# A change to a kernel

A Trainium2 kernel in Tile. Each change is traced through the code before it is run; then its result is given, and at the end why.

## The inputs

From the reference program:

~~~python
D_MODEL = 1024
BATCH = 1
SEQ = 256
DEPTH = 2
N_META = 16
GRID_W = 64
HEAD_DIM = 64
EPS = 1e-6
SSD_HEADS = 4
SSD_HEAD_DIM = 64
SSD_INNER = SSD_HEADS * SSD_HEAD_DIM
SSD_GROUPS = 2
SSD_STATE = 128
SSD_CONV = 5
SSD_CHUNK = 128
SSD_CONV_DIM = SSD_INNER + 2 * SSD_GROUPS * SSD_STATE
GLA_HEADS = 4
GLA_DK = 32
GLA_DV = 64
GLA_KEY = GLA_HEADS * GLA_DK
GLA_VAL = GLA_HEADS * GLA_DV
GLA_GATE_RANK = 16
GLA_GATE_NORM = 16.0
GLA_CHUNK = 64
SWA_Q_HEADS = 4
SWA_KV_HEADS = 2
WINDOW = 128
ATT_BLOCK = 128
G2_Q_HEADS = 4
G2_KV_HEADS = 2
ROPE_THETA = 10000.0
REL_BUCKETS = 32
REL_MAX_DIST = 128
MIX_WIDTH = SSD_INNER + GLA_VAL + SWA_Q_HEADS * HEAD_DIM + G2_Q_HEADS * HEAD_DIM
FFN_DENSE = 2816
N_EXPERTS = 8
TOP_K = 2
FFN_EXPERT = 3584
IN_WIDTH = sum(IN_SIZES)
kernel_name = 'hybrid_parallel_heads_encoder'
~~~

The reference program's inputs, by name, type and shape:

~~~text
x: float32 [1, 256, 1024]
meta_tokens: float32 [16, 1024]
rel_bias: float32 [32, 4]
norm_mix_w: float32 [2, 1024]
norm_ffn_w: float32 [2, 1024]
w_in: float32 [2, 1024, 2856]
ssd_conv_w: float32 [2, 5, 768]
ssd_conv_b: float32 [2, 768]
ssd_dt_bias: float32 [2, 2, 4]
ssd_a_log: float32 [2, 2, 4]
ssd_d: float32 [2, 4]
ssd_norm_w: float32 [2, 256]
gla_gate_w2: float32 [2, 2, 16, 128]
gla_gate_b: float32 [2, 2, 128]
gla_norm_w: float32 [2, 64]
swa_sink: float32 [2, 4]
gqa_q_norm_w: float32 [2, 64]
gqa_k_norm_w: float32 [2, 64]
w_out: float32 [2, 1024, 1024]
ffn_w_gate: float32 [1, 1024, 2816]
ffn_w_up: float32 [1, 1024, 2816]
ffn_w_down: float32 [1, 2816, 1024]
moe_router: float32 [1, 1024, 8]
moe_w_gate: float32 [1, 8, 1024, 3584]
moe_w_up: float32 [1, 8, 1024, 3584]
moe_w_down: float32 [1, 8, 3584, 1024]
final_norm_w: float32 [1024]
~~~

## The kernel

This version passes the check below. Parts that the changes do not touch are left out, as marked.

~~~python
from contextlib import ExitStack
import numpy as np
import concourse.bacc as bacc
import concourse.bass as bass
import concourse.tile as tile
from concourse import bass_utils, mybir
F32 = mybir.dt.float32
F32R = mybir.dt.float32r
I32 = mybir.dt.int32
U32 = mybir.dt.uint32
AF = mybir.ActivationFunctionType
ALU = mybir.AluOpType
AX = mybir.AxisListType
PSUM = bass.MemoryType.PSUM
L = 272
NM = 16
S = 256
D = 1024
DC = 8
IN_W = 2856
FFN = 2816
NE = 8
FE = 3584
C = 96
CA = 64
EPS = 1e-6
NEG = -1.0e30
TOK = ((16, 128), (144, 128), (0, 16))
CHUNKS = ((0, 16), (16, 64), (80, 64), (144, 64), (208, 64))
REL0 = 271
RELW = 543
PARW = 136
# ... lines 33 to 35 left out
    def put(name, a):
        a = np.asarray(a, np.float32)
        if a.shape[0] < 128:
            a = np.concatenate([a, np.zeros((128 - a.shape[0], a.shape[1]), np.float32)])
        off[name] = (sum(x.shape[1] for x in c), a.shape[1])
        c.append(a)
# ... lines 42 to 96 left out
def build(tc, A, out, off):
    nc = tc.nc
    ctx = ExitStack()
    V, SC, GP, PE = nc.vector, nc.scalar, nc.gpsimd, nc.tensor
    def mm(o, a, b, start=True, stop=True, skip=False):
        if skip:
            return PE.matmul(o, a, b, start=start, stop=stop, skip_group_check=True)
        return PE.matmul(o, a, b, start=start, stop=stop)
    ps = ctx.enter_context(tc.tile_pool(name='ps', bufs=1, space=PSUM))
    def bank(tag, name, bufs):
        return ps.tile([128, 512], F32, tag=tag, name=name, bufs=bufs)
    pp = lambda n='pp': bank('pp', n, 2)
    mb_ = lambda n='mm': bank('mm', n, 3)
    bm = lambda n='bm': bank('bm', n, 3)
    cg = ctx.enter_context(tc.tile_pool(name='cg', bufs=1))
    lctx = ExitStack()
    hp = ctx.enter_context(tc.tile_pool(name='hp', bufs=1, side='right'))
    hT = hp.tile([128, DC, L], F32, name='hT', tag='hT')
    cp = lctx.enter_context(tc.tile_pool(name='cp', bufs=1, side='right'))
    wa = ctx.enter_context(tc.tile_pool(name='wa', bufs=3))
    dr = ctx.enter_context(tc.tile_pool(name='dr', bufs=1, space=bass.MemoryType.DRAM))
    def wload(pool, src, nk, width):
        t = pool.tile([128, 2048], F32, tag='w', name='w')[:, :nk * width].rearrange('p (k f) -> p k f', k=nk)
        nc.sync.dma_start(t, src.rearrange('(k p) f -> p k f', p=128))
        return t
    def split(hi, lo, src, eng=None):
        a = SC.copy(hi, src)
        return a, (eng or V).tensor_tensor(lo, src, hi.bitcast(F32), op=ALU.subtract)
    def wsplit(pool, w, bufs, size=2048, parts=1, cols=False):
        k, f = w.shape[1], w.shape[2]
        hl = [pool.tile([128, size], F32R, tag=t, name=t, bufs=bufs)[:, :k * f].rearrange('p (k f) -> p k f', k=k)
              for t in ('wh', 'wl')]
        for i in range(parts):
            ks = slice(i * k // parts, (i + 1) * k // parts), slice(0, f)
            if cols:
                ks = slice(0, k), slice(i * f // parts, (i + 1) * f // parts)
            split(*[t[:, ks[0], ks[1]] for t in (*hl, w)])
        return hl
    def mm3(o, a, b, start, stop):
        PE.matmul(o, a[0], b[0], start=start, stop=False)
        PE.matmul(o, a[0], b[1], start=False, stop=False)
        PE.matmul(o, a[1], b[0], start=False, stop=stop)
    ident = cg.tile([128, 128], F32, name='ident')
    cst = cp.tile([128, A['cst'].shape[1] - 128], F32, name='cst')
    def K(name):
        o, w = off[name]
        return cst[:, o - 128:o - 128 + w]
    bias = [cp.tile([128, 4, L], F32, name=f'bias{j}') for j in range(2)]
    bias4 = cp.tile([128, L], F32, name='bias4')
    par = cp.tile([128, PARW], F32, name='par')
# ... lines 147 to 151 left out
    w2p = cp.tile([64, 2, 2, 128], F32, name='w2p')
    selH = cp.tile([8, 4], F32R, name='selH')
    selP = cp.tile([8, 128], F32R, name='selP')
    ones = cg.tile([128, 128], F32, name='ones')
    nhalf = cg.tile([128, 24], F32, name='nhalf')
    az = [cp.tile([128, 2, 4, 128], F32, name=f'az{d}') for d in range(2)]
    azm = [cp.tile([16, 4, 16], F32, name=f'azm{d}') for d in range(2)]
    rsx = cg.tile([128, 3], F32, name='rsx')
    msx = cg.tile([128, 3], F32, name='msx')
    def col(i):
        return colsP[:, i:i + 1]
    def pow_rs(s_, o_, scale, eps):
        V.tensor_scalar(o_, s_, scale, eps, op0=ALU.mult, op1=ALU.add)
        return GP.tensor_tensor(o_, o_, nhalf[:o_.shape[0], :o_.shape[1]], op=ALU.pow)
    UNITS = ((1024, 136), (1800, 128), (1160, 128), (1288, 256), (256, 256), (512, 256), (768, 256), (0, 256),
             (1544, 256), (2344, 256), (2600, 256), (1832, 256), (2088, 256))
    def load_win(l, us):
        if l == 1 or len(us) > 3:
            us = [UNITS[i] for i in (0, 1, 2, 3, 9, 10, 4, 5, 6, 11, 12, 8, 7)][13 - len(us):]
        return {f0: wload(wa, A['w_in'][l, :, f0:f0 + w], DC, w) for f0, w in us}
# ... lines 172 to 174 left out
    wx = fctx.enter_context(tc.tile_pool(name='wx', bufs=1, side='right', reuse_waits='tile'))
    sctx = ExitStack()
    st = sctx.enter_context(tc.tile_pool(name='st', bufs=1, side='right', reuse_waits='tile'))
    SP = nc.sync
    relb = st.tile([32, 4], F32, name='relb')
    oh = st.tile([32, RELW], F32, name='oh')
    fb = st.tile([4, RELW], F32, name='fb')
# ... lines 182 to 197 left out
    def pair_wx(n):
        return wx.tile([128, DC, L], F32R, name=n, tag=n)
# ... lines 200 to 202 left out
    for c in range(DC):
# ... lines 204 to 206 left out
        sq = st.tile([128, L], F32, name='sq0', bufs=4)
# ... lines 208 to 216 left out
    scr0 = dr.tile([4, RELW], F32, name='scr0')
    scr = dr.tile([128, 4 * RELW], F32, name='scr')
# ... lines 219 to 227 left out
    def late_setup(st):
        V.tensor_copy(selH, K('sel8')[:8])
        V.tensor_copy(selP, w2p[0:8, 0, 0, :])
        mskd = st.tile([128, 4 * L], F32, name='mskd', tag='P', bufs=3)[:, :3 * L]
# ... lines 232 to 243 left out
    def bcast_rs(dst, rs_cols):
        for (o, n), r in zip(TOK, rs_cols):
            mm(dst[:, o:o + n], r.to_broadcast([n, 128]), ident[:n, :n])
    class Stats:
        def __init__(self, pool, eng):
            self.pool, self.eng = pool, eng
            self.acc = pool.tile([128, L], F32, name='sqa', tag='gq')
        def add(self, src, c):
            if c == 0:
                SC.activation(self.acc, src, AF.Square)
                return
            sq = self.pool.tile([128, L], F32, name='sq', tag='ca', bufs=2)
            SC.activation(sq, src, AF.Square)
            self.eng.tensor_tensor(self.acc, self.acc, sq, op=ALU.add)
        def rs(self, bk=mb_):
            b = bk('stat')
            V.memset(rsx, 1.0)
            with tc.manual_schedule(engines={mybir.EngineType.PE}):
                for i, (o, n) in enumerate(TOK):
                    mm(b[:n, i:i + 1], self.acc[:, o:o + n], ones[:, 0:1], start=(i == 0), skip=True)
            V.tensor_scalar(rsx[:, 0:2], b[:, 0:2], 1.0 / D, EPS, op0=ALU.mult, op1=ALU.add)
            V.tensor_scalar(rsx[:16, 2:3], b[:16, 2:3], 1.0 / D, EPS, op0=ALU.mult, op1=ALU.add)
            V.tensor_copy(msx, rsx)
            return GP.tensor_tensor(rsx, rsx, nhalf[:, :3], op=ALU.pow)
    def rs_rows(pool, bk=mb_):
        r = pool.tile([128, L], F32, name='rsBs', tag='rsBs')
        b = bk('rsB')
        bcast_rs(b, [rsx[:n, i:i + 1] for i, (o, n) in enumerate(TOK)])
        SC.copy(r, b[:, :L])
        return r
    def apply_norm(pool, tmp, r, w0):
        uT = [pool.tile([128, DC, L], F32R, name=n, tag=n) for n in ('uTh', 'uTl')]
        b = pp('rsB')
        bcast_rs(b, [r[:n, i:i + 1] for i, (o, n) in enumerate(TOK)])
        for c in range(DC):
            t = tmp.tile([128, L], F32, name='un', tag='ca', bufs=2)
            V.scalar_tensor_tensor(t, hT[:, c, :], col(w0 + c), b[:, :L], op0=ALU.mult, op1=ALU.mult)
            split(uT[0][:, c, :], uT[1][:, c, :], t)
        return uT
    def mixers(l, uT, un, wk, wx, q0, rooted=None):
        rsB = None
        mixT = []
        def put(c, ts, src):
            if not mixT:
                mixT.extend(pair(n, t) if l else wx.tile([128, DC, L], F32R, name=n, tag=t)
                            for n, t in (('mixh', 'uTh'), ('mixl', 'uTl')))
            split(mixT[0][:, c, ts], mixT[1][:, c, ts], src)
        NQ = L - q0
        QT = TOK if q0 == 0 else TOK[:2]
        meta = q0 == 0
        def wcols(f0, fw):
            for a, w in UNITS:
                if a <= f0 and f0 + fw <= a + w:
                    return un[a], f0 - a
            raise ValueError(f0)
        wcnt = [0]
        tg = {'b': bm, 'p': pp, 'm': mb_}
        def gpv(where, i):
            return GP if str(i) in where else V
        def wpair():
            wcnt[0] += 1
            if l == 1 and wcnt[0] % 3 == 1:
                w = wf.tile([128, 2048], F32R, tag='w', name='wx')
            elif l == 0 and wcnt[0] % 4 > 1:
                w = up.tile([128, DC * L], F32R, name='wx', tag=('uTh', 'uTl')[wcnt[0] % 2])
            else:
                w = wo.tile([128, 2048], F32R, tag='w', name='wx')
            return [t.rearrange('p (k f) -> p k f', k=DC) for t in (w[:, 0:1024], w[:, 1024:2048])]
        def proj_mm(hl, name, t0):
            b = pp(name)
            for c in range(DC):
                PE.matmul(b[:, :L - t0], hl[0][:, c, :], uT[0][:, c, t0:], start=(c == 0), stop=False)
                PE.matmul(b[:, :L - t0], hl[0][:, c, :], uT[1][:, c, t0:], start=False, stop=False)
            for c in range(DC):
                PE.matmul(b[:, :L - t0], hl[1][:, c, :], uT[0][:, c, t0:], start=False, stop=(c == DC - 1))
            return b
        def proj(f0, name, t0=0, eng=None):
            t, o = wcols(f0, 128)
            hl = wpair()
            with ExitStack() as after:
                if l == 0 and name in ['gq', 'gk']:
                    after.enter_context(tc.issue_after(un_[0].ins))
                    after.enter_context(tc.issue_after(un_[1].ins))
                split(hl[0], hl[1], t[:, :, o:o + 128], eng)
            return proj_mm(hl, name, t0)
        def evac(dst, b):
            if rsB is None:
                SC.copy(dst, b[:, :L])
            else:
                V.tensor_tensor(dst, b[:, :L], rsB, op=ALU.mult)
        def projv(f0, nblk, dst, bk):
            for i in range(nblk):
                b = proj(f0 + 128 * i, 'v', eng=gpv(('012', '2')[l], (f0 + 128 * i) // 128 % 10))
                t = wk.tile([128, L + 4], F32, name='vT', tag='xp', bufs=2)[:, :L]
# ... lines 338 to 353 left out
        def col_rs(r, b, scale):
            V.memset(r, 1.0)
            for i, (o, n) in enumerate(QT):
                V.tensor_scalar(r[:n, i:i + 1], b[:n, i:i + 1], scale, EPS, op0=ALU.mult, op1=ALU.add)
            GP.tensor_tensor(r, r, nhalf[:, :3], op=ALU.pow)
# ... lines 359 to 365 left out
        dx, dn = (wk.tile([128, L], F32, name=n, tag=n)[:8] for n in ('dx', 'dn'))
        du = wk.tile([8, L], F32, name='du', tag='e', bufs=2)
        dl = wk.tile([8, L], F32, name='dl', tag='e', bufs=2)
        s3 = wk.tile([8, 3, L], F32, name='s3')
        xg, gn = (wk.tile([128, 2 * L], F32, name=n, tag=n).rearrange('p (d t) -> p d t', d=2) for n in ('xg', 'gn'))
# ... lines 371 to 378 left out
        ga = wk.tile([64, L], F32, name='ga', tag='ca', bufs=2)
# ... lines 380 to 388 left out
        V.tensor_scalar(du, dn, 1.0, None, op0=ALU.add)
# ... lines 390 to 400 left out
        gq, gk = (wk.tile([128, L], F32, name=n, tag=n) for n in ('gq', 'gk'))
        gv = wk.tile([128, 768], F32, name='gv', tag='gv').rearrange('p (j f) -> p j f', j=3)
# ... lines 403 to 407 left out
        V.scalar_tensor_tensor(xg, xg, 0.0, gn, op0=ALU.min, op1=ALU.subtract)
        gb = wk.tile([128, 2, L], F32, name='gb')
        V.tensor_tensor_scan(gb[:, 0, :], K('mf'), xg[:, 0, :], 0.0, op0=ALU.mult, op1=ALU.add)
        V.tensor_tensor_scan(gb[:, 1, ::-1], K('mb')[:, ::-1], xg[:, 1, ::-1], 0.0, op0=ALU.mult, op1=ALU.add)
        eb, en = (wk.tile([128, 2 * L], F32, name=n, tag=n).rearrange('p (d t) -> p d t', d=2) for n in ('eb', 'en'))
# ... lines 413 to 426 left out
        s3s = [wk.tile([8, 2, L], F32R, name=n) for n in ('s3h', 's3l')]
        def steps():
            V.scalar_tensor_tensor(du, du, -1.0, dn, op0=ALU.add, op1=ALU.subtract)
            V.scalar_tensor_tensor(dl, dx, 0.0, dl, op0=ALU.max, op1=ALU.add)
            V.tensor_tensor(s3[:, 2, :], dl, du, op=ALU.subtract)
            V.tensor_scalar(dx, s3[:, 2, :], acol[:, l:l + 1], None, op0=ALU.mult)
            onesL = ones[:8, 0:1].to_broadcast([8, L])
            V.tensor_tensor_scan(s3[:, 0, :], onesL, dx, 0.0, op0=ALU.mult, op1=ALU.add)
            V.tensor_tensor_scan(s3[:, 1, ::-1], onesL, dx[:, ::-1], 0.0, op0=ALU.mult, op1=ALU.add)
            for i_ in range(2):
                V.tensor_scalar(s3[:, i_, :], s3[:, i_, :], s3[:, i_, 143:144], K('sgn')[:8, i_:i_ + 1],
                                op0=ALU.subtract, op1=ALU.mult)
            split(s3s[0], s3s[1], s3[:, 0:2, :])
        def silu(*a, **kw):
            with tc.issue_after(last[0].ins):
                last[0] = SC.activation(*a, AF.Silu, **kw)
        xc = wk.tile([128, 6, L], F32, name='xc')
        zT = wk.tile([128, 2, L], F32, name='zT')
        rT = wk.tile([128, 2, L], F32, name='rT')
        qk = wk.tile([128, 3, L], F32, name='qk')
        av = wk.tile([128, 3, 128], F32, name='av')
        sq_ = wk.tile([128, 3, L], F32, name='sqk')
        sv = wk.tile([128, 3, 128], F32, name='sv')
        def conv(i):
            b = proj(256 + 128 * i, 'xbc', eng=gpv(('', '3')[l], i))
            xp = wk.tile([128, L + 4], F32, name='xpad', tag='xp', bufs=2)
# ... lines 453 to 455 left out
            ca = wk.tile([128, L], F32, name='ca', tag='ca', bufs=2)
# ... lines 457 to 464 left out
        def blocks():
            projv(1288, 2, gv, bm)
            yield
            yield from rest_a()
            for i in range(6):
                conv(i)
                if i == 1:
                    steps()
                yield
        def gate(f0, dst, name):
            for i in range(2):
                b = proj(f0 + 128 * i, name, t0=q0, eng=gpv(('01', '1')[l], i))
                d = dst[:, i, q0:]
                if rsB is not None:
                    x = wk.tile([128, L + 4], F32, name='gx', tag='xp', bufs=2)[:, :NQ]
                    V.scalar_tensor_tensor(x, b[:, :NQ], 0.5, rsB[:, q0:], op0=ALU.mult, op1=ALU.mult)
                else:
                    x = wk.tile([128, L + 4], F32, name='gx', tag='xp', bufs=2)[:, :NQ]
# ... lines 483 to 486 left out
        def rest_a():
            for a in range(3):
                b = proj(2344 + 128 * a, 'aq', eng=gpv(('', '0')[l], a))
                SC.copy(qk[:, a, :], b[:, :L])
                yield
            projv(2728, 1, av, bm)
            yield
        def rest_s():
            for a in range(3):
                b = proj(1832 + 128 * a, 'sq')
                if a == 2:
                    evac(sq_[:, a, :], b)
                elif l == 0:
                    V.scalar_tensor_tensor(sq_[:, a, :], b[:, :L], 0.125, rsB, op0=ALU.mult, op1=ALU.mult)
                else:
                    SC.activation(sq_[:, a, :], b[:, :L], AF.Copy, scale=0.125)
                yield
            projv(2216, 1, sv, bm)
            yield
        def exp(o, i, func=AF.Exp, **kw):
            last[1:] = last[1:] or [last[0]]
            with tc.issue_after(last[1].ins):
                return SC.activation(o, i, func, **kw)
        def ssd():
            xk = wk.tile([128, 3, 256], F32, name='xk', tag='xk')
# ... lines 512 to 516 left out
            tk = wk.tile([128, 3, 3, 8], F32, name='tk')
# ... lines 518 to 525 left out
            w8 = wx.tile([128, 4 * L], F32, name='w8', tag='A2')[:, :1024].rearrange('p (a t) -> p a t', a=8)
# ... lines 527 to 531 left out
            Bm = wk.tile([128, 2, 2, 32], F32, name='Bm')
# ... lines 533 to 535 left out
            t4 = wk.tile([128, 6, 4], F32, name='t4')
            m4 = wk.tile([128, 6], F32, name='m4')
# ... lines 538 to 542 left out
            x4 = wk.tile([128, 2 * L], F32, name='x4', tag='xg')[:, :256].rearrange('p (h c) -> p h c', h=4)
# ... lines 544 to 547 left out
            cbs = wx.tile([128, 2, 2, L], F32, name='cbs', tag='A1')
# ... lines 549 to 558 left out
            e4 = wk.tile([128, L], F32, name='e4', tag='gq')
# ... lines 560 to 564 left out
            if meta:
# ... lines 566 to 570 left out
                w4 = wk.tile([128, 2, 16], F32, name='w4')
# ... lines 572 to 584 left out
            if meta:
# ... lines 586 to 591 left out
                em = wk.tile([128, 2, 4, 16], F32, name='em')
# ... lines 593 to 602 left out
            for h in range(4):
# ... lines 604 to 608 left out
                pab = wk.tile([128, 2, 256], F32, name='pab', tag='pab', bufs=2)
                SC.copy(pab, b.rearrange('p (d t) -> p d t', d=2))
                for j in range(2):
# ... lines 612 to 614 left out
                    e = wk.tile([128, L], F32, name='e', tag='e', bufs=2)
                    d1 = wk.tile([128, 128], F32, name='d1', tag='d1', bufs=2)
# ... lines 617 to 655 left out
            ry = wk.tile([128, 3], F32, name='ry')
# ... lines 657 to 666 left out
        def head_stats(srcs, nh, scales, name, bk, raw=False):
            w = 2 * len(srcs)
            b = bk(name)
            for a, s_ in enumerate(srcs):
                sq = wk.tile([128, L], F32, name='sqm', tag='ca', bufs=2)
# ... lines 672 to 674 left out
            r = wk.tile([128, 3, len(srcs), 2], F32, name=name, tag=name)
            toks, eps_ = QT if nh else TOK, {}
            for P_, j0, j1 in ((128, 0, 2), (16, 2, len(toks))):
                if j0 == j1:
                    continue
                for a0, a1, sc_, ep in scales:
                    for i0, i1 in ([(i, i + 1) for i in range(j0, j1)] if raw else [(j0, j1)]):
                        e_ = ep
                        if raw:
                            if i0 == 0:
                                me = wk.tile([128, 3], F32, name='epx', tag='epx', bufs=4)
# ... lines 686 to 694 left out
        def head_bcast(b, r, a, toks):
            for j, (o, n) in enumerate(toks):
                for e in range(2):
                    mm(b[64 * e:64 * e + 64, o:o + n], r[:n, j, a, e:e + 1].to_broadcast([n, 64]), ident[:n, :n])
        def gla():
# ... lines 700 to 705 left out
            kt = wk.tile([128, 2, 3, 128], F32, name='kt', tag='xk')
# ... lines 707 to 715 left out
            qbd = [wx.tile([128, 4, L], F32, name=f'qbd{d}', tag=f'A{d + 1}') for d in range(2)]
# ... lines 717 to 735 left out
            def stc(d, c):
                par = 0 if c == 0 else (c - 1) % 2
                o = (d * 4 + c - d) * 64
                return stp[par][:, o:o + 64]
            sst = wk.tile([128, 640], F32, name='sst', tag='sst').rearrange('p (d c v) -> p d c v', d=2, c=5)
# ... lines 741 to 753 left out
            for j in range(2):
# ... lines 755 to 760 left out
                a = wk.tile([128, 4, 128], F32, name='azs', tag='pab', bufs=2)
# ... lines 762 to 817 left out
        def pt_tile():
            pts[0] += 1
            n = pts[0] % (4, 6)[l]
            if n < (2, 4)[l]:
                t = wk.tile([128, 512], F32, name='PT', tag='PT', bufs=(2, 4)[l])
            else:
                t = wk.tile([128, 2 * L], F32, name='PT', tag=('eb', 'en')[n % 2])[:, :512]
            return t.rearrange('p (h t) -> p h t', h=4)
        def attend(j, bk, q2, kf, v, v4, swa, ch):
            def qkh(h, qs):
                p0 = 64 * (h % 2)
                return q2[p0:p0 + 64, h // 2, qs], kf[(h % 2) ^ (h // 2)][p0:p0 + 64, :]
            b = bk('at')
            if j < 2:
                t0 = TOK[j][0]
                P = wk.tile([128, 4 * L], F32, name='P', tag='P', bufs=3).rearrange('p (h t) -> p h t', h=4)
                nm = wk.tile([128, 4], F32, name='nm', tag='nm', bufs=3)
                den = wk.tile([128, 4], F32, name='den', tag='den', bufs=3)
# ... lines 836 to 857 left out
                Pm = wk.tile([128, 4, 32], F32, name='Pm', tag='Pm', bufs=1)
                GP.tensor_copy(Pm, P[:, :, 0:32])
                yield
                PT = [pt_tile() for _ in range(2)]
                PTm = wk.tile([128, 128], F32, name='PTm', tag='PTm', bufs=2)
# ... lines 863 to 877 left out
                ot = wk.tile([128, 768], F32, name='ot', tag='gv')[:, :256]
# ... lines 879 to 886 left out
            P = wk.tile([128, L], F32, name='P4', tag='P4', bufs=1)
            nm, den = (wk.tile([128, 1], F32, name=n, tag=n, bufs=2) for n in ('nm4', 'den4'))
# ... lines 889 to 912 left out
            PT = pt_tile()
# ... lines 914 to 925 left out
        def rep4(v, name, tag, size):
            b = bm(name)
            mm(b[:, :128], K('r4z')[:16], v[:16, 2, :])
            v4 = wk.tile([128, size], F32, name=name, tag=tag)[:, :256].rearrange('p (h c) -> p h c', h=4)
            V.tensor_tensor(v4.rearrange('p (g r) c -> p g r c', g=2),
                            b[:, :128].rearrange('p (g c) -> p g c', g=2)[:, :, None, :].to_broadcast([128, 2, 2, 64]),
                            K('hsel').rearrange('p (g r) -> p g r', g=2)[:, :, :, None].to_broadcast([128, 2, 2, 64]),
                            op=ALU.mult)
            return v4
        def swapped(k, name, tag):
            b = bm(name)
            mm(b[:, :L], K('swap'), k)
            ks = wk.tile([128, L], F32, name=name, tag=tag)
            V.tensor_copy(ks, b[:, :L])
            return ks
        def gqa():
# ... lines 942 to 945 left out
            for i in range(2):
                rw = wk.tile([128, 128], F32, name=f'rw{i}')
# ... lines 948 to 950 left out
            for a in range(3):
# ... lines 952 to 954 left out
                t2 = wk.tile([128, L], F32, name='t2', tag='ca', bufs=2)
# ... lines 956 to 964 left out
        def swa():
            sv4 = rep4(sv, 'sv4', 'sst', 640)
            ks = swapped(sq_[:, 2, :], 'sks', 'dn')
            yield
            at['s'] = (sq_[:, 0:2, :], (sq_[:, 2, :], ks), sv, sv4, True, 4)
        at = {}
        def late(n, g, *a):
            for _ in range(n):
                yield
            yield from g(*a)
        def stream(j, k, bk):
            while k not in at:
                yield
            yield from attend(j, bk, *at[k])
        def together(*gs):
            live = list(gs)
            while live:
                for g in list(live):
                    try:
                        next(g)
                    except StopIteration:
                        live.remove(g)
        def gla_gate():
            yield from gate(1544, rT, 'gr')
            yield from gla_end()
        def ssd_gate():
            yield from gate(0, zT, 'z')
            yield
# ... lines 993 to 1000 left out
    def w_out(l, mixT, q0, done):
        ready = []
        for i, c0 in enumerate((2, 6, 4, 0)):
            w = wload(wa, A['w_out'][l, 128 * c0:128 * c0 + 256], 2, D)
            for n in range(2):
                t = (wf if l == 1 and (2 * i + n) % 3 == 2 else wo).tile([128, 2048], F32R, tag='w', name='wx')
# ... lines 1007 to 1025 left out
    up = ctx.enter_context(tc.tile_pool(name='up', bufs=1, reuse_waits='tile'))
    wo = ctx.enter_context(tc.tile_pool(name='wo', bufs=2, reuse_waits='tile'))
    def pair(name, tag):
        return up.tile([128, DC * L], F32R, name=name, tag=tag).rearrange('p (c t) -> p c t', c=DC)
    def raw_split(u, h, m, w0):
        SC.activation(u[0][:, m, :], h, AF.Copy, scale=col(w0 + m))
        return V.scalar_tensor_tensor(u[1][:, m, :], h, col(w0 + m), u[0][:, m, :].bitcast(F32), op0=ALU.mult, op1=ALU.subtract)
    with tc.tile_pool(name='wk0', bufs=1, reuse_waits='tile') as wk:
        mixT = mixers(0, uT, win, wk, wx, 0)
    wf = ctx.enter_context(tc.tile_pool(name='wf', bufs=1, reuse_waits='tile'))
    mp = ctx.enter_context(tc.tile_pool(name='mp', bufs=1, reuse_waits='tile'))
    sj = mp.tile([128, 4], F32, name='sj')
    rj = mp.tile([128, 2], F32, name='rj')
    rt = mp.tile([128, DC, NE], F32, name='rt')
    fwc = mp.tile([128, DC], F32, name='fwc')
    cm = mp.tile([128, 392], F32, name='cm')
    iotaC, gt, all1, iota8 = cm[:, 0:128], cm[:, 128:256], cm[:, 256:384], cm[:, 384:392]
    with tc.tile_pool(name='fw', bufs=1, reuse_waits='tile') as fw, \
            tc.tile_pool(name='wb', bufs=2, reuse_waits='tile') as wb:
        stt = Stats(fw, V)
        uT = [pair(n, n) for n in ('uTh', 'uTl')]
        def stat_split(h, m):
            lo = raw_split(uT, h, m, 16)
            if m < 8 - 3:
                stt.add(h, m)
            elif m < 7:
                left.append((h, m))
            else:
                for a in left + [(h, m)]:
                    with tc.issue_after(lo.ins):
                        stt.add(*a)
# ... lines 1057 to 1060 left out
        fp = fctx.enter_context(tc.tile_pool(name='fp', bufs=1, reuse_waits='tile'))
        fcnt, rsB = [0], None
        def fload(*a):
            fcnt[0] += 1
            return wload({'a': wa, 'b': wb}['aaabb'[(fcnt[0] - 1) % 5]], *a)
        scnt = [0]
        def fsplit(w):
            scnt[0] += 1
            k, f = w.shape[1], w.shape[2]
            if scnt[0] % 3 != 2:
                hl = [fw.tile([128, 2048], F32R, tag='fw', name='fw', bufs=4)[:, :k * f].rearrange('p (k f) -> p k f', k=k)
# ... lines 1072 to 1076 left out
            for i in range(2):
                t = wo.tile([128, 2048], F32R, tag='w', name='wx')
# ... lines 1079 to 1083 left out
        ff = [fp.tile([128, 22, L], F32R, name=n) for n in ('ffh', 'ffl')]
        for f0 in range(0, FFN, 256):
# ... lines 1086 to 1088 left out
            for i in range(2):
# ... lines 1090 to 1096 left out
                sg = fp.tile([128, L], F32, name='sg', tag='sg', bufs=2)
# ... lines 1098 to 1107 left out
        for m2 in range(4):
# ... lines 1109 to 1115 left out
            for mi in range(2):
                m = 2 * m2 + mi
                t = fp.tile([128, L], F32, name='sg', tag='sg', bufs=2)
# ... lines 1119 to 1126 left out
    sp = ctx.enter_context(tc.tile_pool(name='sp', bufs=1, reuse_waits='tile'))
    with tc.tile_pool(name='wk1', bufs=1, reuse_waits='tile') as wk:
        mixT = mixers(1, uT, win, wk, wk, 16, rooted)
    def stat_logit(h, m):
        if not lgp:
            lgp.append(bm('lg'))
        with tc.manual_schedule(engines={mybir.EngineType.PE}):
            for j in range(2):
                t0 = TOK[j][0]
                mm(lgp[0][:, NE * j:NE * j + NE], h[:, t0:t0 + 128], rt[:, m, :], start=(m == 0 and j == 0),
                   stop=(m == DC - 1), skip=True)
        n, c = m // 4, m % 4
        if c == 0:
            hrb.extend(bm('hr') for _ in range(2))
        for j in range(2):
            t0 = TOK[j][0]
            PE.transpose(hrb[j][:, 128 * c:128 * c + 128], h[:, t0:t0 + 128], ident)
        if c == 3:
            for j in range(2):
                jk = ep.tile([128, 512], F32, name='jk', tag='jk', bufs=2)
                SC.activation(jk, hrb[j], AF.Square, accum_out=sj[:, 2 * j + n:2 * j + n + 1])
            for j in range(2):
                SC.copy(hr[:, j, 512 * n:512 * n + 512], hrb[j])
            del hrb[:]
    hrb = []
    lctx.close()
    wb = ctx.enter_context(tc.tile_pool(name='wb2', bufs=4, side='right', reuse_waits='tile'))
    mq = ctx.enter_context(tc.tile_pool(name='mq', bufs=1, reuse_waits='tile'))
    ep = ctx.enter_context(tc.tile_pool(name='ep', bufs=1, reuse_waits='tile'))
    hq = ctx.enter_context(tc.tile_pool(name='hq', bufs=1, reuse_waits='tile'))
    hr = hq.tile([128, 2, D], F32, name='hr')
    w_out(1, mixT, 16, stat_logit)
    def rstd_rows(r, ss):
        V.tensor_scalar(r, ss, 1.0 / D, EPS, op0=ALU.mult, op1=ALU.add)
        GP.tensor_tensor(r, r, nhalf[:, :2], op=ALU.pow)
    gat = mq.tile([128, 2, NE], F32, name='gat')
    rk = mq.tile([128, 2, NE], F32, name='rk')
    mxi = mq.tile([128, 1], I32, name='mxi')
    lg = mq.tile([128, 2, NE], F32, name='lg')
    v8 = mq.tile([128, 2, 8], F32, name='v8')
    i8 = mq.tile([128, 2, 8], U32, name='i8')
    f8 = mq.tile([128, 2, 8], F32, name='f8')
    ohs = mq.tile([128, 2, 2, NE], F32, name='ohs')
    sel = mq.tile([128, 2, NE], F32, name='sel')
    gg = mq.tile([128, 2, 2], F32, name='gg')
    mx = mq.tile([128, 1], F32, name='mx')
    rx = mq.tile([128, 2], F32, name='rx')
# ... lines 1174 to 1193 left out
    cnti = mq.tile([128, NE], I32, name='cnti')
    V.tensor_copy(cnti, b2[:, :NE])
    cnt, wdma = [0], []
    wc = ctx.enter_context(tc.tile_pool(name='wc', bufs=6, reuse_waits='tile'))
    slots = {'a': wa, 'b': wb, 'c': wc, 'o': wo}
    wm = A['moe_w']
    nb = FE // 512
    def eslot(k, src, nk):
        if k in 'uU':
            t = up.tile([128, DC * L], F32, name='w', tag='uTl' if k == 'u' else 'uTh')
        elif k == 'h':
            t = hp.tile([128, DC * L], F32, name='w', tag='hT')
        else:
            t = slots[k].tile([128, 2048], F32, name='w', tag='w')
        t = t[:, :2048].rearrange('p (k f) -> p k f', k=nk)
        wdma.append(nc.sync.dma_start(t, src.rearrange('p (k f) -> p k f', k=nk)))
        return t
    def eload(src, nk):
        if early:
            return early.pop(0)
        cnt[0] += 1
        return eslot(order[(cnt[0] - 1) % len(order)], src, nk)
    def gu_units(w, fb):
        return [(w[fb, u], 4) for u in range(4)]
    def dn_units(w, fb):
        return [(w[fb, u], 2) for u in (4, 5)]
    first, order = 'bbbbccccccaaaoouUh', 'bbbbccccccaaaoouU'
    def ahead(slots_, i):
        us = []
        for j in range(i, i + 4):
            e, fb = steps[j]
            us += gu_units(wm[e], fb) + (dn_units(wm[steps[j - 1][0]], steps[j - 1][1]) if j > i else [])
        return [eslot(k, *u) for k, u in zip(slots_, us)]
    steps = [(e, fb) for e in range(NE) for fb in range(nb)]
    early = ahead(first, 0)
    acc = hp.tile([128, DC * L], F32, name='acc', tag='hT')[:, :2 * D].rearrange('p (j f) -> p j f', j=2)
    def more(n, body):
        if n is None:
            return body()
        with tc.If(n > CA):
            body()
    def select(rcol, gcol, rj):
        Gr = ep.tile([128, 2, C], F32, name='Gr')
        for j in range(2):
            V.tensor_scalar(Gr[:, j], iotaC[:, :C], rcol[j], rj[:, j:j + 1], op0=ALU.is_equal, op1=ALU.mult)
        G2 = ep.tile([128, 2, 2, CA], F32, name='G2')
        G4 = ep.tile([128, 2, 4, 32], F32, name='G4')
        for j in range(2):
            for t, a, n in ((G2, 0, 2), (G4, CA, 4)):
                V.tensor_scalar(t[:, j], iotaC[:, None, a:a + 128 // n].to_broadcast([128, n, 128 // n]), rcol[j], gcol[j],
                                op0=ALU.is_equal, op1=ALU.mult)
        return G2.rearrange('p j a c -> p j (a c)'), G4.rearrange('p j a c -> p j (a c)'), Gr
    def turn(G2, G4, _):
        b = pp('gT')
        for i, G in enumerate((G2, G4)):
            for j in range(2):
                PE.transpose(b[:, 256 * i + 128 * j:256 * i + 128 * j + 128], G[:, j], ident)
        b = b.rearrange('p (i t) -> p i t', i=2)
        gc = ep.tile([128, 2], F32, name='gc', tag='gc', bufs=2)
        V.tensor_reduce(gc, b, axis=AX.X, op=ALU.add)
        GT = ep.tile([128, 2, 256], F32R, name='GT', tag='GT', bufs=2)
        V.tensor_scalar(GT, b, 0.0, None, op0=ALU.is_gt)
        return GT[:, 0], GT[:, 1], gc
    def pick(xe, Gr, k4, bk=pp, after=None):
        b = bk('xe')
        with tc.issue_after(after.ins) if after else ExitStack(), tc.manual_schedule(engines={mybir.EngineType.PE}):
            for kk in range(4):
                k = 4 * k4 + kk
                for j in range(2):
                    last = mm(b[:, C * kk:C * kk + C], hr[:, j, 128 * k:128 * k + 128], Gr[:, j],
                              start=(j == 0), stop=(j == 1))
        V.tensor_tensor(xe[:, 4 * k4:4 * k4 + 4, :], b[:, :4 * C].rearrange('p (k c) -> p k c', k=4),
                        fwc[:, 4 * k4:4 * k4 + 4, None].to_broadcast([128, 4, C]), op=ALU.mult)
        return last
    def new_xe():
        return ep.tile([128, DC, C], F32, name='xe', tag='xe', bufs=2)
    def gate_up(xe, w_, fb, n, between=None):
        b, b4 = mb_('gu'), mb_('gx')
        V.memset(b4[:, :256], 0.0)
        units = gu_units(w_, fb)
        for p_ in range(2):
            ws = [eload(*u) for u in units[2 * p_:2 * p_ + 2]]
            for k in range(DC):
                for s_ in range(2):
                    mm(b[64 * s_:64 * s_ + 64, 256 * p_:256 * p_ + 256], xe[:, k, 0:CA], ws[k // 4][:, k % 4, 256 * s_:256 * s_ + 256],
                       start=(p_ == 0 and k == 0), stop=(k == DC - 1), skip=True)
            def rest():
                for k in range(DC):
                    for q in range(4):
                        mm(b4[32 * q:32 * q + 32, 128 * p_:128 * p_ + 128], xe[:, k, CA:C], ws[k // 4][:, k % 4, 128 * q:128 * q + 128],
                           start=False, stop=(k == DC - 1), skip=True)
            more(n, rest)
            if p_ == 0 and between:
                between()
        return b, b4
    def act(b, b4):
        sg = ep.tile([128, 256], F32, name='esg', tag='esg', bufs=2)
        s4 = ep.tile([128, 128], F32, name='es4', tag='es4', bufs=2)
        for t, b_, w in ((sg, b, 256), (s4, b4, 128)):
            SC.activation(t, b_[:, :w], AF.Silu)
            V.tensor_tensor(t, t, b_[:, w:2 * w], op=ALU.mult)
        return sg, s4
    def turn_sg(sg, s4):
        b = pp('ehT')
        for i in range(2):
            PE.transpose(b[:, 128 * i:128 * i + 128], sg[:, 128 * i:128 * i + 128], ident)
        PE.transpose(b[:, 256:384], s4, ident)
        eh = ep.tile([128, 384], F32, name='eh', tag='eh', bufs=2)
        SC.copy(eh, b[:, :384])
        return eh
    def down(dn, eh, w_, fb, n):
        ws = [eload(*u) for u in dn_units(w_, fb)]
        for c in range(4):
            o = 128 * (c % 2) + 64 * (c // 2)
            for s_ in range(2):
                mm(dn[0][64 * s_:64 * s_ + 64, :], eh[:, o:o + 64], ws[c // 2][:, c % 2, 512 * s_:512 * s_ + 512],
                   start=(fb == 0 and c == 0), stop=(fb == nb - 1 and c == 3), skip=True)
        if fb == 0:
            for d in dn[1:]:
                V.memset(d, 0.0)
        def rest():
            for i in range(2):
                for c in range(4):
                    mm(dn[1 + i][32 * c:32 * c + 32, :], eh[:, 256 + 32 * c:288 + 32 * c],
                       ws[c // 2][:, c % 2, 512 * i:512 * i + 512], start=False, stop=(fb == nb - 1), skip=True)
        more(n, rest)
    def gated(dn, gc):
        oe = ep.tile([128, 2, 512], F32R, name='oe')
        t = wf.tile([128, 2048], F32R, tag='w', name='oe4')
        oe4 = [t[:, a:a + 1024].rearrange('p (n f) -> p n f', n=2) for a in (0, 1024)]
        for h in range(2):
            p_, q_ = slice(64 * h, 64 * h + 64), slice(64 - 64 * h, 128 - 64 * h)
            SC.activation(oe[p_, h], dn[0][p_], AF.Copy, scale=gc[p_, 0:1])
            V.scalar_tensor_tensor(oe[q_, h], dn[0][p_], gc[p_, 0:1], oe[p_, h].bitcast(F32), op0=ALU.mult, op1=ALU.subtract)
        for i in range(2):
            SC.activation(oe4[0][:, i], dn[1 + i], AF.Copy, scale=gc[:, 1:2])
            V.scalar_tensor_tensor(oe4[1][:, i], dn[1 + i], gc[:, 1:2], oe4[0][:, i].bitcast(F32), op0=ALU.mult, op1=ALU.subtract)
        return oe, oe4
    def scatter(oe, oe4, GT, GT4, n, to, fro):
        for i in range(2):
            for j in range(2):
                b = pp('sct')
                mm(b, GT[:, 128 * j:128 * j + 128], oe[:, i])
                def rest():
                    for p_ in range(2):
                        mm(b, GT4[:, 128 * j:128 * j + 128], oe4[p_][:, i], start=False, stop=(p_ == 1), skip=True)
                more(n, rest)
                V.tensor_tensor(to[:, j, 512 * i:512 * i + 512], fro[:, j, 512 * i:512 * i + 512], b, op=ALU.add)
    sel_of = lambda e: select([rk[:, j, e:e + 1] for j in range(2)], [gat[:, j, e:e + 1] for j in range(2)], rx)
    banks = lambda: [bm('dn') for _ in range(3)]
    S_, T_, X_, dn, oes, sgs, nr = {}, {}, {0: new_xe()}, {}, {}, {}, {}
    Gr0 = ep.tile([128, 2, C], F32, name='Gr0', tag='Gr')
    for j in range(2):
        last = V.tensor_scalar(Gr0[:, j], iotaC[:, :C], rk[:, j, 0:1], rx[:, j:j + 1], op0=ALU.is_equal, op1=ALU.mult)
    pick(X_[0], Gr0, 1, mb_, pick(X_[0], Gr0, 0, mb_))
    with tc.issue_after(last.ins):
        V.tensor_tensor(gg[:, :, 1:2], v8[:, :, 1:2], v8[:, :, 0:1], op=ALU.subtract)
        for j in range(2):
            SC.activation(gg[:, j, 1:2], gg[:, j, 1:2], AF.Exp, scale=rx[:, j:j + 1])
        V.tensor_scalar(gg[:, :, 0:1], gg[:, :, 1:2], 1.0, None, op0=ALU.add)
        V.reciprocal(gg[:, :, 0:1], gg[:, :, 0:1])
        V.tensor_tensor(gg[:, :, 1:2], gg[:, :, 1:2], gg[:, :, 0:1], op=ALU.mult)
        for j in range(2):
            V.tensor_scalar(gat[:, j], ohs[:, j, 0], gg[:, j, 0:1], None, op0=ALU.mult)
            V.scalar_tensor_tensor(gat[:, j], ohs[:, j, 1], gg[:, j, 1:2], gat[:, j], op0=ALU.mult, op1=ALU.add)
        S_[0] = sel_of(0)
    def finish(i, eh):
        e, fb = steps[i]
        if fb == 0:
            dn[e] = banks()
        down(dn[e], eh, wm[e], fb, nr[e])
        if fb == nb - 1 and e < NE - 1:
            oes[e] = gated(dn.pop(e), T_[e][2])
    with tc.manual_schedule(engines={mybir.EngineType.PE}):
        for i, (e, fb) in enumerate(steps):
            ehs = []
            if fb == 0:
                nr[e] = nc.values_load(cnti[0:1, e:e + 1], engines=[mybir.EngineType.PE], min_val=0, max_val=S)
            def between():
                if i > 0:
                    ehs.append(turn_sg(*sgs.pop(i - 1)))
                if fb == 0:
                    T_[e] = turn(*S_[e])
                if fb == 2 and e > 0:
                    scatter(*oes.pop(e - 1), *T_.pop(e - 1)[:2], nr[e - 1], acc, hr if e == 1 else acc)
                if fb == 3 and e + 1 < NE:
                    S_[e + 1] = sel_of(e + 1)
                    X_[e + 1] = new_xe()
                if fb in (4, 5) and e + 1 < NE:
                    pick(X_[e + 1], S_[e + 1][2], fb - 4)
            bgu = gate_up(X_[e], wm[e], fb, nr[e], between)
            if ehs:
                finish(i - 1, ehs[0])
            with tc.high_priority(200) if i == len(steps) - 1 else ExitStack():
                sgs[i] = act(*bgu)
    def final(fin, res):
        for n in range(2):
            fs = slice(512 * n, 512 * n + 512)
            for j in range(2):
                h = acc[:, j, fs]
                jk = ep.tile([128, 512], F32, name='jk', tag='jk', bufs=2)
                SC.activation(jk, h, AF.Square, accum_out=sj[:, 2 * j + n:2 * j + n + 1])
                (GP if j in [1] else V).tensor_tensor(res[:, j, fs], h, fin[:, fs], op=ALU.mult)
        V.tensor_tensor(rj, sj[:, 0::2], sj[:, 1::2], op=ALU.add)
        rstd_rows(rj, rj)
        for j in range(2):
            for n in range(2):
                fs = slice(512 * n, 512 * n + 512)
                if (j, n) == (0, 1):
                    SC.activation(res[:, j, fs], res[:, j, fs], AF.Copy, scale=rj[:, j:j + 1])
                else:
                    V.tensor_scalar(res[:, j, fs], res[:, j, fs], rj[:, j:j + 1], None, op0=ALU.mult)
            nc.sync.dma_start(out[0, 128 * j:128 * j + 128, :], res[:, j])
    with tc.high_priority(200):
        eh = turn_sg(*sgs.pop(i))
    fin = ep.tile([128, D], F32, name='fin', tag='fin')
    finish(i, eh)
    with tc.issue_after(wdma[-1].ins):
        SP.dma_start(fin, A['final_norm_w'][None, :].to_broadcast([128, D]))
    scatter(*gated(dn[NE - 1], T_[NE - 1][2]), *T_[NE - 1][:2], nr[NE - 1], acc, acc)
    res = up.tile([128, DC * L], F32, name='res', tag='uTl')[:, :2 * D].rearrange('p (j f) -> p j f', j=2)
    final(fin, res)
    most = nc.values_load(mxi[0:1, 0:1], min_val=0, max_val=S)
    with tc.If(most > C):
        rk2 = ep.tile([128, 2, NE], F32, name='rk2')
        V.tensor_copy(rk2, rk)
        order = 'abab'
        for _ in range((S - 1) // C):
            V.tensor_scalar(rk2, rk2, -float(C), None, op0=ALU.add)
            with tc.For_i(0, NE, 1) as e:
                rc = ep.tile([128, 2, 2], F32, name='rc')
                V.tensor_copy(rc[:, 0, :], rk2[:, :, bass.ds(e, 1)].rearrange('p j o -> p (j o)'))
                V.tensor_copy(rc[:, 1, :], gat[:, :, bass.ds(e, 1)].rearrange('p j o -> p (j o)'))
                w = wm[bass.ds(e, 1)].rearrange('o b u p f -> (o b) u p f')
                sl = select([rc[:, 0, j:j + 1] for j in range(2)], [rc[:, 1, j:j + 1] for j in range(2)], rx)
                GT, GT4, gc = turn(*sl)
                xe = new_xe()
                for k4 in range(2):
                    pick(xe, sl[2], k4)
                do = banks()
                for fb in range(nb):
                    down(do, turn_sg(*act(*gate_up(xe, w, fb, None))), w, fb, None)
                scatter(*gated(do, gc), GT, GT4, None, acc, acc)
        fin = ep.tile([128, D], F32, name='fin', tag='fin')
        GP.dma_start(fin, A['final_norm_w'][None, :].to_broadcast([128, D]))
        final(fin, res)
    ctx.close()
_INS = ['rel_bias', 'w_in', 'w_out', 'ffn_w_gate', 'ffn_w_up', 'ffn_w_down', 'moe_router', 'final_norm_w']
def _laid(g):
    h = np.concatenate([g('meta_tokens'), g('x')[0]], axis=0)
    rows = [g('norm_mix_w').reshape(16, 128), g('norm_ffn_w')[0].reshape(8, 128), g('ssd_conv_w').reshape(60, 128),
            g('ssd_conv_b').reshape(12, 128), g('ssd_norm_w').reshape(4, 128), g('gla_gate_b').reshape(4, 128),
            np.tile(g('gla_norm_w'), (1, 2)), np.tile(g('gqa_q_norm_w'), (1, 2)), np.tile(g('gqa_k_norm_w'), (1, 2)),
            g('norm_ffn_w')[1].reshape(8, 128)]
    par = np.zeros((128, PARW), np.float32)
    par[:, 0:118] = np.concatenate(rows, axis=0).T
    par[:8, 118:120] = g('ssd_dt_bias').reshape(2, 8).T
    par[:8, 120:122] = g('ssd_a_log').reshape(2, 8).T
    par[:, 122:126] = np.repeat(g('ssd_d').reshape(2, 2, 2).transpose(2, 1, 0), 64, axis=0).reshape(128, 4)
    par[:, 126:134] = np.broadcast_to(g('swa_sink').reshape(1, 8), (128, 8))
    par[:, 134:136] = np.repeat(g('swa_sink').T, 32, axis=0)
    w2p = np.zeros((4, 16, 2, 2, 128), np.float32)
    w2p[0, :8, 0, 0] = np.arange(8)[:, None] % 4 == (np.arange(128) // 32)[None]
    for d in range(2):
        w2p[2 + d, :, :, d] = g('gla_gate_w2')[:, d].transpose(1, 0, 2)
    nb = FE // 512
    moe = np.empty((NE, nb, 6, 128, 2048), np.float32)
    for i, n in enumerate(('moe_w_gate', 'moe_w_up')):
        moe[:, :, 2 * i:2 * i + 2] = g(n)[0].reshape(NE, 2, 4, 128, nb, 512).transpose(0, 4, 1, 3, 2, 5).reshape(NE, nb, 2, 128, 2048)
    moe[:, :, 4:6] = g('moe_w_down')[0].reshape(NE, nb, 2, 2, 128, D).transpose(0, 1, 2, 4, 3, 5).reshape(NE, nb, 2, 128, 2048)
    return {'moe_w': moe, 'hT0': h.T.reshape(DC, 128, L).transpose(1, 0, 2), 'par': par, 'w2p': w2p.reshape(64, 2, 2, 128)}
def kernel(**inputs):
# ... lines 1466 to 1470 left out
    A = {n: nc.dram_tensor(f"in_{n}", a.shape, mybir.dt.from_np(a.dtype), kind="ExternalInput").ap()
         for n, a in arrays.items()}
    out = nc.dram_tensor("out", (1, S, D), F32, kind="ExternalOutput").ap()
# ... lines 1474 to 1478 left out
~~~

## The check

Each version is built for the chip and then run in the instruction-level simulator with its race detector on. The run must end, and the outputs must be finite and agree with the reference within bounds. A version can fail by a data race, a semaphore race, a deadlock, NaN or inf, wrong values, a read of memory that it has not written, or a refusal by the build. The simulator fills memory that was never written with NaN and refuses most reads of bytes that still belong to an earlier tile. Tile gives a tile its slot at its first write; tiles of one tag take their slots in the order in which the code first writes them, while other ready work may be reordered; a deadlock over slots is found when the kernel is built. The race detector takes semaphore waits and drains, with what follows from them, as order. Queue order serves between TensorE's matmuls and transposes, except in the row-tile case below; on another engine it does not order a compute instruction's write after an earlier compute instruction's read, whatever the distance. It also counts as data races, when nothing orders them, two engines on one PSUM bank and 32-partition quadrant, reads included; two matmuls from different row tiles of one tiling mode into one bank and quadrant; and two Pool instructions in which different Q7 cores both read or both write the same 16 partitions, the cores being counted from each operand's start partition. A wait on an engine's compute instruction covers its earlier compute instructions. Most reads of SBUF or PSUM bytes last written under another tensor's name are refused, padding included.

## Change 1, to the kernel above

~~~diff
--- before.py
+++ after.py
@@ -1232,9 +1232,9 @@
             return body()
         with tc.If(n > CA):
             body()
-    def select(rcol, gcol, rj):
-        Gr = ep.tile([128, 2, C], F32, name='Gr')
-        for j in range(2):
+    def select(rcol, gcol, rj, norm=True):
+        Gr = ep.tile([128, 2, C], F32, name='Gr') if norm else None
+        for j in range(2 if norm else 0):
             V.tensor_scalar(Gr[:, j], iotaC[:, :C], rcol[j], rj[:, j:j + 1], op0=ALU.is_equal, op1=ALU.mult)
         G2 = ep.tile([128, 2, 2, CA], F32, name='G2')
         G4 = ep.tile([128, 2, 4, 32], F32, name='G4')
@@ -1265,8 +1265,17 @@
         V.tensor_tensor(xe[:, 4 * k4:4 * k4 + 4, :], b[:, :4 * C].rearrange('p (k c) -> p k c', k=4),
                         fwc[:, 4 * k4:4 * k4 + 4, None].to_broadcast([128, 4, C]), op=ALU.mult)
         return last
-    def new_xe():
-        return ep.tile([128, DC, C], F32, name='xe', tag='xe', bufs=2)
+    def new_xe(n=1):
+        return ep.tile([128, n, DC, C], F32, name='xe', tag=f'xe{n}', bufs=n)
+    def pick2(xe, Gr, k2):
+        b = pp('xe')
+        for kk in range(2):
+            k = 2 * k2 + kk
+            for j in range(2):
+                mm(b[:, 2 * C * kk:2 * C * kk + 2 * C].rearrange('p (n c) -> p n c', n=2), hr[:, j, 128 * k:128 * k + 128], Gr[:, j],
+                   start=(j == 0), stop=(j == 1))
+        V.tensor_tensor(xe[:, :, 2 * k2:2 * k2 + 2].rearrange('p n k c -> p k n c'), b[:, :4 * C].rearrange('p (k n c) -> p k n c', k=2, n=2),
+                        fwc[:, 2 * k2:2 * k2 + 2, None, None].to_broadcast([128, 2, 2, C]), op=ALU.mult)
     def gate_up(xe, w_, fb, n, between=None):
         b, b4 = mb_('gu'), mb_('gx')
         V.memset(b4[:, :256], 0.0)
@@ -1339,9 +1348,10 @@
                         mm(b, GT4[:, 128 * j:128 * j + 128], oe4[p_][:, i], start=False, stop=(p_ == 1), skip=True)
                 more(n, rest)
                 V.tensor_tensor(to[:, j, 512 * i:512 * i + 512], fro[:, j, 512 * i:512 * i + 512], b, op=ALU.add)
-    sel_of = lambda e: select([rk[:, j, e:e + 1] for j in range(2)], [gat[:, j, e:e + 1] for j in range(2)], rx)
+    sel_of = lambda e, norm: select([rk[:, j, e:e + 1] for j in range(2)], [gat[:, j, e:e + 1] for j in range(2)], rx, norm)
+    Gr2 = []
     banks = lambda: [bm('dn') for _ in range(3)]
-    S_, T_, X_, dn, oes, sgs, nr = {}, {}, {0: new_xe()}, {}, {}, {}, {}
+    S_, T_, X_, dn, oes, sgs, nr = {}, {}, {0: new_xe()[:, 0]}, {}, {}, {}, {}
     Gr0 = ep.tile([128, 2, C], F32, name='Gr0', tag='Gr')
     for j in range(2):
         last = V.tensor_scalar(Gr0[:, j], iotaC[:, :C], rk[:, j, 0:1], rx[:, j:j + 1], op0=ALU.is_equal, op1=ALU.mult)
@@ -1356,7 +1366,7 @@
         for j in range(2):
             V.tensor_scalar(gat[:, j], ohs[:, j, 0], gg[:, j, 0:1], None, op0=ALU.mult)
             V.scalar_tensor_tensor(gat[:, j], ohs[:, j, 1], gg[:, j, 1:2], gat[:, j], op0=ALU.mult, op1=ALU.add)
-        S_[0] = sel_of(0)
+        S_[0] = sel_of(0, False)
     def finish(i, eh):
         e, fb = steps[i]
         if fb == 0:
@@ -1377,10 +1387,22 @@
                 if fb == 2 and e > 0:
                     scatter(*oes.pop(e - 1), *T_.pop(e - 1)[:2], nr[e - 1], acc, hr if e == 1 else acc)
                 if fb == 3 and e + 1 < NE:
-                    S_[e + 1] = sel_of(e + 1)
-                    X_[e + 1] = new_xe()
-                if fb in (4, 5) and e + 1 < NE:
-                    pick(X_[e + 1], S_[e + 1][2], fb - 4)
+                    S_[e + 1] = sel_of(e + 1, e == 0)
+                if fb == 3 and e == 0:
+                    X_[1] = new_xe()[:, 0]
+                if fb in (4, 5) and e == 0:
+                    pick(X_[1], S_[1][2], fb - 4)
+                if fb == 2 and e % 2 and e + 1 < NE:
+                    Gr2[:] = [ep.tile([128, 2, 2, C], F32, name='Gr2', tag='Gr2')]
+                    for j in range(2):
+                        for n in range(2):
+                            V.tensor_scalar(Gr2[0][:, j, n], iotaC[:, :C], rk[:, j, e + 1 + n:e + 2 + n], rx[:, j:j + 1],
+                                            op0=ALU.is_equal, op1=ALU.mult)
+                    xe2 = new_xe(2)
+                    X_[e + 1], X_[e + 2] = xe2[:, 0], xe2[:, 1]
+                    Gr2.append(xe2)
+                if fb in (3, 4, 5, 6) and e % 2 and e + 1 < NE:
+                    pick2(Gr2[1], Gr2[0], fb - 3)
             bgu = gate_up(X_[e], wm[e], fb, nr[e], between)
             if ehs:
                 finish(i - 1, ehs[0])
@@ -1427,7 +1449,7 @@
                 w = wm[bass.ds(e, 1)].rearrange('o b u p f -> (o b) u p f')
                 sl = select([rc[:, 0, j:j + 1] for j in range(2)], [rc[:, 1, j:j + 1] for j in range(2)], rx)
                 GT, GT4, gc = turn(*sl)
-                xe = new_xe()
+                xe = new_xe()[:, 0]
                 for k4 in range(2):
                     pick(xe, sl[2], k4)
                 do = banks()
~~~

### Trace

**Step 1. The diff, hunk by hunk.**
- `select(..., norm=True)`: `Gr` (tag `Gr`, 768 B per partition) is made only when `norm` holds.
- `new_xe(n=1)`: shape `[128, n, DC, C]`, tag `xe{n}`, `bufs=n`. The single tag `xe` with 2 slots becomes `xe1` with 1 slot of 3072 B and `xe2` with 2 slots of 6144 B.
- `pick2`: new; one `pp` bank, four matmuls of 192 columns, one VectorE evacuation.
- `sel_of` takes `norm`; `Gr2 = []`; `X_[0]` is `new_xe()[:, 0]`.
- `S_[0] = sel_of(0, False)`.
- `between`: expert 1 keeps `pick`; pairs (2,3), (4,5), (6,7) are built during e = 1, 3, 5 in a `Gr2` tile (1536 B) and an `xe2` tile.
- The overflow loop uses `new_xe()[:, 0]`.

**Step 2. Who fills each X_ and each S_?**
X_[0] comes from the prologue and X_[1] from e=0. e=1 gives X_[2] and X_[3], e=3 gives 4 and 5, e=5 gives 6 and 7. At e=7, `e + 1 < NE` is false. `S_[e + 1]` is still made at fb 3 of each e from 0 to 6, and `turn(G2, G4, _)` ignores its third member. `S_[1][2]` is real because `e == 0` gives `norm=True`. No missing key and no None operand is reached.

**Step 3. Is `pick2` legal and complete?**
For k2 from 0 to 3, k = 2·k2 + kk covers 0..7. The output columns 192·kk .. 192·kk+191 end at 384, inside the 512-column bank. `Gr[:, j]` is [128, 2, 96], matching the output view. The two groups are consecutive: kk=0 closes before kk=1 begins with `start`. Its clear drops only bits, never the finished data, as the Trainium skill's PSUM page states. The evacuation shapes are [128, 2, 2, 96] on all three operands, with one PSUM input. All of xe2 is written by fb 3..6, before its first read at fb 0 of the next expert.

**Step 4. Slots of `xe2` and `Gr2`.**
At e=3, fb 3, the second xe2 tile is first written while X_[3] is in use; two slots serve. At e=5 the third tile takes the slot of (2,3), whose last read was at e=3, fb 6. `Gr2` has the pool's default of one slot: it is rewritten at e=3, fb 2, after its last reader at e=1, fb 6. These close.

**Step 5. Space.**
Visible bytes in the expert phase: cg 1184, wa 24576, up 17408, wo 16384, wf 8192, mp 1920, hp 8704, wb2 32768, mq 736, hq 8192, wc 49152; together 169216.
New ep: jk 4096, Gr 768, G2 1024, G4 1024, gc 64, GT 4096, xe1 3072, xe2 12288, Gr2 1536, esg 2048, es4 1024, eh 3072, oe 4096, fin 4096, rk2 and rc 96; together 42400.
The sum is 211616 against about 208 KiB, some 212,800, which leaves about 1,200 B. Tiles in left-out lines (pool `sp`, lines 1174 to 1193, lines 147 to 151) could consume that, so the total cannot be settled. The printed lines show a fit.

**Step 6. Does one slot of `xe1` suffice for X_[0] and X_[1]?**
X_[0] is read by `gate_up(X_[e], ...)` for every fb of e=0, fb 0 to 6. X_[1] is made at fb 3 and first written by the `V.tensor_tensor` of `pick(X_[1], S_[1][2], 0)` at fb 4. Before the change the tag had two slots. Now that write must wait until X_[0] is released, which means after the last TensorE matmul of `gate_up` at fb 6.

**Step 7. Is the wait harmless, the matmuls merely sitting in PSUM?**
The loop runs under `tc.manual_schedule(engines={PE})`, so TensorE keeps the code's order. `pp` has two banks. Calls of `pp` during e=0, from fb 4 on:
- fb 4, `between`: `turn_sg` takes `ehT` in bank A, freed by `SC.copy(eh, ...)`. `pick` fills `xe` in bank B, and its evacuation waits for X_[0], so B stays held.
- fb 5, `between`: `turn_sg` takes A and frees it. `pick` with k4=1 fills A; its evacuation writes the same X_[1] tile and waits too, so A stays held.
- fb 6: the p_=0 matmuls run. Then `if p_ == 0 and between: between()` calls `turn_sg(*sgs.pop(5))`, whose `b = pp('ehT')` is first written by a PE transpose. It needs A or B.

**Step 8. Can anything free A or B?**
Only the two evacuations read those banks. Both need the `xe1` slot. That slot needs the fb 6, p_=1 matmuls on `xe[:, k, 0:CA]`, plus `rest` on `xe[:, k, CA:C]`. Those stand behind the blocked transposes in TensorE's order. The ring is: transposes at fb 6 → pick's evacuation → release of X_[0] → p_=1 matmuls of fb 6 → transposes. VectorE reordering does not help, since the missing item is the slot. `mb_` and `bm` are other tags and supply no `pp` bank.

**Step 9. Could the prologue picks loosen this?**
They use `mb_` banks and write X_[0] itself before the loop, so they release nothing later. With `n` defaulting to 1, `bufs=n` is exactly 1. The ring stands on every schedule.

**Step 10. The overflow branch.**
`new_xe()[:, 0]` with one slot is written and then consumed within each iteration, with no early write of a following tile. `select` keeps `norm=True` there. No fault arises in that branch.

**Step 11. Weighing.**
The ring over the single `xe1` slot and the two `pp` banks is certain from the printed lines. A space refusal is only possible, through unseen tiles. No race or wrong value was found in the pair path. The forecast is that the scheduler finds no way forward during expert 0 and a deadlock is reported at build.

Verdict before the run: it deadlocks (chance of passing: 4 in 100).

### Result

The version deadlocked.

~~~text
DeadlockException: Deadlock detected!
Tile Gr2_9968 (needed by I-9969, InstTensorScalarPtr from kernel.py::1399) is waiting for a slot of tag 'Gr2' (without tag= or offset=, a tile's tag is its name) of pool 'ep' (bufs=1); all of that tag's slots are held by Gr2_7822.
Tile G2_7970 (needed by I-7972, InstTensorScalarPtr from kernel.py::1243) is waiting for a slot of tag 'G2' (without tag= or offset=, a tile's tag is its name) of pool 'ep' (bufs=1); all of that tag's slots are held by G2_6879.
Tile G4_7971 (needed by I-7973, InstTensorScalarPtr from kernel.py::1243) is waiting for a slot of tag 'G4' (without tag= or offset=, a tile's tag is its name) of pool 'ep' (bufs=1); all of that tag's slots are held by G4_6880.
Tile xe_6885 (needed by I-7040, InstTensorTensor from kernel.py::1265) is waiting for a slot of tag 'xe1' of pool 'ep' (bufs=1); all of that tag's slots are held by xe_6379.
Tile w_7881 (needed by I-7882, InstDMACopy from kernel.py::1209) is waiting for a slot of tag 'w' (without tag= or offset=, a tile's tag is its name) of pool 'wc' (bufs=6); all of that tag's slots are held by w_7393, w_7431, w_7433, w_7499, w_7501, w_7552.
Tile w_8035 (needed by I-8036, InstDMACopy from kernel.py::1209) is waiting for a slot of tag 'w' (without tag= or offset=, a tile's tag is its name) of pool 'wa' (bufs=3); all of that tag's slots are held by w_7554, w_7592, w_7594.
Tile w_8067 (needed by I-8068, InstDMACopy from kernel.py::1209) is waiting for a slot of tag 'w' (without tag= or offset=, a tile's tag is its name) of pool 'wo' (bufs=2); all of that tag's slots are held by w_7651, w_7653.
Tile w_8132 (needed by I-8133, InstDMACopy from kernel.py::1209) is waiting for a slot of tag 'uTl' of pool 'up' (bufs=1); all of that tag's slots are held by w_7707.
Tile w_8183 (needed by I-8184, InstDMACopy from kernel.py::1209) is waiting for a slot of tag 'uTh' of pool 'up' (bufs=1); all of that tag's slots are held by w_7709.
[cut]
~~~

## Trying a fix

Steps 6 to 8 found it: xe_6885, X_[1], lacks the sole `xe1` slot, held by xe_6379, X_[0]; the other printed waits follow, and the message is cut. Putting every xe tile on the two pair-sized slots supplies room and spares the 3072 B of `xe1`.

~~~diff
--- before.py
+++ after.py
@@ -1266,6 +1266,6 @@
                         fwc[:, 4 * k4:4 * k4 + 4, None].to_broadcast([128, 4, C]), op=ALU.mult)
         return last
-    def new_xe(n=1):
-        return ep.tile([128, n, DC, C], F32, name='xe', tag=f'xe{n}', bufs=n)
+    def new_xe():
+        return ep.tile([128, 2, DC, C], F32, name='xe', tag='xe', bufs=2)
     def pick2(xe, Gr, k2):
         b = pp('xe')
@@ -1399,5 +1399,5 @@
                             V.tensor_scalar(Gr2[0][:, j, n], iotaC[:, :C], rk[:, j, e + 1 + n:e + 2 + n], rx[:, j:j + 1],
                                             op0=ALU.is_equal, op1=ALU.mult)
-                    xe2 = new_xe(2)
+                    xe2 = new_xe()
                     X_[e + 1], X_[e + 2] = xe2[:, 0], xe2[:, 1]
                     Gr2.append(xe2)
~~~

X_[0] and X_[1] take separate slots. Pair (2,3) reuses X_[0]'s, pair (4,5) X_[1]'s and pair (6,7) that of (2,3), each after its last matmul in TensorE order. Unused halves are never read. The traced total falls from 211616 to 208544 B, leaving about 4,300. Unseen tiles could still exceed that, and scheduling past expert 0 is untested; passing is likely. Chance of passing: 80 in 100.

The patched version passed the check.

The pass confirms that the ring is gone and that no space refusal follows at the traced 208544 B; the patched version was not run on a chip. It does not settle whether 211616 B would have fitted. The patch cures the fault and adds no order. It gives up the separate one-expert tag: X_[0], X_[1] and the overflow tiles leave half a slot unused. Both edits were run together.

## Why change 1 failed

The deciding rule is slot counting, from the code and the message: a tile's first write waits until a slot of its tag is free, so two tiles alive together need two slots. That wait alone would only delay X_[1]; by the code, the fixed TensorE order and the two `pp` banks close it into a ring. The printed part of the message names no PSUM wait, so that the waiting picks held both banks is read from the code.

In the passing kernel the tag `xe` had `bufs=2`, so X_[1]'s evacuation did not wait for X_[0].

On a chip. The build stops while the instructions are being ordered, so no program exists and nothing reaches a chip.

The trace in hindsight. Steps 6 to 8 decided it and hold.

Recounted, step 5 holds: 169216 + 42400 = 211616, leaving about 1,200 B of about 212,800. The patched version's pass does not settle its doubt about left-out tiles for the failing version, since the patched version needs 3072 B less. Steps 3 and 4 raised no fault, and the patched version passes with `pick2`, `Gr2` and the two pair-sized slots. Step 10 judged the overflow branch with one slot; the patched version gives it two, so the run does not test that judgement.

To carry over. When a change splits or renames a pool tag, recount the slots of each new tag against tiles alive together. If the next tile is written before the last read of the current one, follow the PSUM banks its blocked evacuations hold through the fixed TensorE order.
